# A change to a kernel

A Trainium2 kernel in raw Bass. Each change is traced through the code before it is run; then its result is given, and at the end why.

## The inputs

From the reference program:

~~~python
D_MODEL = 1024
BATCH = 1
SEQ = 256
DEPTH = 1
CONV_WIDTH = 512
CONV_K = 31
HGRN_HEADS = 4
HGRN_DK = 128
HGRN_DV = 128
HGRN_KW = HGRN_HEADS * HGRN_DK
HGRN_VW = HGRN_HEADS * HGRN_DV
CHUNK = 64
MEM_LEN = 256
XA_HEADS = 4
XA_HEAD_DIM = D_MODEL // XA_HEADS
N_GROUPS = 4
EXPERTS_PER_GROUP = 8
N_EXPERTS = N_GROUPS * EXPERTS_PER_GROUP
TOP_K = 2
D_FF = 512
EPS = 1e-6
ROUTER_BIAS_SCALE = 0.01
_COLS = (CONV_WIDTH, CONV_WIDTH, HGRN_KW, HGRN_KW, HGRN_VW, HGRN_VW, D_MODEL, D_MODEL)
IN_COLS = sum(_COLS)
SPLITS = [sum(_COLS[:i]) for i in range(1, len(_COLS))]
DEPTH_2 = 2
GRID_W = 64
CTX_LEN = 256
HEAD_DIM = 64
NA_HEADS = D_MODEL // 2 // HEAD_DIM
NA_WIN_ROWS = 8
NA_WIN_COLS = 16
DIFF_HEAD_DIM = 64
DIFF_V_DIM = 2 * DIFF_HEAD_DIM
DIFF_HEADS = D_MODEL // 2 // DIFF_V_DIM
NA_WIDTH = NA_HEADS * HEAD_DIM
DIFF_QK_WIDTH = DIFF_HEADS * 2 * DIFF_HEAD_DIM
DIFF_V_WIDTH = DIFF_HEADS * DIFF_V_DIM
ATTN_OUT_WIDTH = NA_WIDTH + DIFF_V_WIDTH
CONV_WIDTH_2 = 3
def setup_inputs(seed=0):
    out = dict(first_inputs(seed))
    for name, value in second_inputs(seed + 1).items():
        if name != "x":
            out[name + "_2"] = value
    return out
def setup_inputs(seed=0):
    import zlib
    import numpy as np
    out = dict(_drawn_inputs(seed))
    spreads = {}
    factors = {'norm_mix_g': 2.85,
     'conv_ln_b': 13.709,
     'hgrn_onorm_g': 5.743,
     'norm_xa_g': 8.0,
     'norm_mem_g': 3.864,
     'router_group_b': 64.0,
     'router_expert_b': 21.376,
     'na_rpb_2': 4.899,
     'conv_b': 8.0,
     'conv_ln_g': 8.0,
     'norm_ffn_g': 8.0}
    for name, (base, spread) in spreads.items():
        noise = np.random.default_rng([zlib.crc32(name.encode()), seed]).standard_normal(out[name].shape)
        drawn = base * np.exp(spread * noise) if base else spread * noise
        out[name] = jnp.asarray(drawn.astype(out[name].dtype))
    for name, factor in factors.items():
        out[name] = (out[name] * factor).astype(out[name].dtype)
    return out
~~~

## The kernel

This version passes the check below. Parts that the changes do not touch are left out, as marked.

~~~python
from contextlib import ExitStack
import concourse.bass as bass
from concourse import mybir
F32 = mybir.dt.float32
U32 = mybir.dt.uint32
I32 = mybir.dt.int32
F32R = mybir.dt.float32r
ALU = mybir.AluOpType
ACT = mybir.ActivationFunctionType
AX = mybir.AxisListType
P = 128
T = 256
TT = T // P
D = 1024
KC = D // P
# ... lines 16 to 30 left out
FCHUNK = 256
NCHUNK = FF2 // FCHUNK
NMOD = 9
NAH, HD = 8, 64
DH = 4
GRID = 64
KEYS = 2 * T
EPS = 1e-6
LAM_INIT = 0.2
# ... lines 40 to 51 stand in the diff
U_HGRN, U_MIX = U_CONV + 1, U_CONV + 6
U_XQ, U_XK, U_XV, U_XO = (U_MIX + 4 + 2 * k for k in range(1, 5))
U_MOE = U_XO + 6
def u_mod(m):
    if m < MOD_IN:
        return u_in(m + 2) - 2
    if m < MOD_LEVELS:
# ... lines 59 to 65 stand in the diff
FFN_UNITS = NCHUNK + (NCHUNK + 1) // 2
U_FFN = [0] * 5
EARLY_TILES = 18
EARLY_PIECES = 52
U_QUADS = U_MOE + 6 * PAIRS - 1
U_FFN[0] = U_QUADS + 15 * QUADS
U_FFN[1] = U_FFN[0] + 5
U_ATT = U_FFN[1] + FFN_UNITS + 2
U_ATTO = U_ATT + 6
# ... lines 75 to 81 stand in the diff
Q_FFN = [0, PIECES, 2 * PIECES + KC, 3 * PIECES + KC, 4 * PIECES + 5 * KC]
Q_ATTO, Q_CM = 2 * PIECES, 4 * PIECES + KC
Q_CMO = Q_CM + 3 * KC
Q_END = Q_FFN[4] + PIECES
E_FFN, E_ATTO, E_CMO = (0, 40, 72, 96, 128), 64, 120
R_MIX, R_XA, R_MEM, R_FFN = 0, 8, 16, 24
R_CONVB, R_LNG, R_LNB, R_LB, R_ONORM, R_SUBLN, R_NG2, R_C, R_CCTX, R_END = 32, 36, 40, 44, 52, 53, 54, 102, 110, 118
R2_TAPS, R2_END = 0, TAPS * CC
R3_MODB, R3_CONV2, R3_END = 0, 72, 96
R4_END = 72
SCRATCH = 14336
def program(nc, x_in, mem, params, w_in, conv_w_out, hgrn_w_out, w_mix_out, xa_w_q, xa_w_k, xa_w_v, xa_w_o, norm_ffn_g,
# ... lines 94 to 97 left out
    with ctx:
# ... lines 99 to 102 left out
        with ExitStack() as between:
            x_split, w_split, d_split, h_split = (
                between.enter_context(nc.sbuf_tensor(name, shape, F32R))
                for name, shape in (("x_split", [P, 2, KC, T]), ("w_split", [P, 2, 2, 2, KC, P]), ("d_split", [P, 2, 2, D]),
                                    ("h_split", [P, 2, 2, T])))
        with ExitStack() as between:
            xs, wp, hs = (
                between.enter_context(nc.sbuf_tensor(name, shape, F32R))
                for name, shape in (("xs", [P, KC, 2, T]), ("wp", [P, SLOTS, 2, KC, P]), ("hs", [P, 8, 2, T])))
        with ExitStack() as between:
            _, _, home_0, _, back_r, home_1, y_split = (
                between.enter_context(nc.sbuf_tensor(name, shape, F32R))
                for name, shape in (("until_ht", [P, KC, 2, T]), ("until_home", [P, 2560]), ("home_0", [P, D]), ("until_back", [P, 1280]),
                                    ("back_r", [P, T]), ("home_1", [P, D]), ("y_split", [P, 2, D])))
        with ExitStack() as between:
            _, two_halves, _, in_acc, in_query, o_lo, in_cum, o_hi = (
                between.enter_context(nc.sbuf_tensor(name, shape, F32R))
                for name, shape in (("until_scratch", [P, KC, 2, T]), ("two_halves", [P, 2 * D]), ("until_acc", [P, P]), ("in_acc", [P, D]),
                                    ("in_query", [P, D]), ("o_lo", [P, CC, T]), ("in_cum", [P, D]), ("o_hi", [P, CC, T])))
        with ExitStack() as between:
            _, hi_r, _, ring_r, _, side_r, gate_r = (
                between.enter_context(nc.sbuf_tensor(name, shape, F32R))
# ... lines 125 to 135 left out
        desc = sb("desc", [P, PER_GROUP + 4 * BATCH + EXPERTS + 2 + KC])
        cols = sb("cols", [P, 4, P])
        means = sb("means", [P, 2, P])
        tmp = sb("tmp", [P, 512])
# ... lines 140 to 148 left out
        mod = sb("mod", [P, 2, NMOD, 2, KC])
        mod_scale = sb("mod_scale", [P, 8, KC])
        silu_c = sb("silu_c", [P, KC, 32 + 2 * BATCH - 2])
# ... lines 152 to 157 left out
        lam_in = tmp[:, T:2 * T].rearrange("p (a b) -> p a b", a=4)
        lo = ctx.enter_context(nc.psum_tensor("lo", [P, 4, 512], F32))
        hi = ctx.enter_context(nc.psum_tensor("hi", [P, 4, 512], F32))
        ident, rot = mats[:, 0, :], mats[:, 1, :]
        def part(at, *shape):
            n = 1
            for s in shape:
                n *= s
            v = scratch[:, at:at + n]
            if len(shape) == 1:
                return v
            if len(shape) == 2:
                return v.rearrange("p (a b) -> p a b", a=shape[0])
            return v.rearrange("p (a b c) -> p a b c", a=shape[0], b=shape[1])
# ... lines 172 to 218 left out
        def up_unit(f, s):
            c = s // 2
            if f == 0:
                return U_FFN[0] + c - 8 if c > 7 else U_QUADS + 15 * (c // 2) + 5 * (c % 2)
            return U_FFN[f] + c + 2 * ((c > 4) + (c > 8))
        def down_units(f, p):
            if f == 0:
                return tuple(U_FFN[0] + 3 + j if p == 2 else U_QUADS + 15 * (2 * p + j) + 10 for j in range(2))
            return tuple(U_FFN[f] + (5, 11, 15)[p] + j for j in range(2))
# ... lines 228 to 235 left out
        def source(q):
# ... lines 237 to 240 left out
            if Q_CM <= q < Q_CMO:
                c, j = (q - Q_CM) // 3, (q - Q_CM) % 3
                return four(U_CM + 3 * (c // 4) + j, c)
            if Q_CMO <= q < Q_FFN[4]:
                return four(U_CMO + (q - Q_CMO) // 4, q - Q_CMO)
# ... lines 246 to 303 left out
        def mx_weights(p):
            n, i = (U_CONV, U_HGRN, U_MIX, U_MIX + 1)[p // 4], p % 4
            many = 4 if p < 8 else 2
# ... lines 307 to 309 left out
            return n, w, home[:].rearrange("p (k n) -> p k n", k=many), rest
# ... lines 311 to 327 left out
        cg_sig, upad, acc = part(0, CC, T), part(1024, CC, 286), part(2176, CC, T)
        qT, kT, cum = part(3200, CC, T), part(4224, CC, T), part(5248, CC, T)
        eb = [part(6272, CC, T), part(0, CC, T)]
        qk = [part(7296, CC, T), part(1024, CC, T)]
        grT = part(8320, CC, T)
        vtok = side[:, 1, 0:TT * CW].rearrange("p (t n) -> p t n", t=TT)
        gcT, grT2 = part(9344, KC, T), part(11392, KC, T)
        ST = ht[:, 0:CC, 0:T].rearrange("p h (t s) -> p h t s", t=TT)
        S01 = ht[:, CC:CC + 2, 0:T].rearrange("p a (b s) -> p a b s", b=2)
        oN = part(4224, CC, T)
        reset = part(0, CC * T)
        merged = side[:, 1, :].rearrange("p (c t) -> p c t", c=KC)
        LEVELS = 7
        xq, xk, xv = part(4096, KC, T), part(6144, KC, T), part(0, TT, D)
        xp, xpt, xo = part(2048, XH, TT, T), part(12 * D, 2, 2, T), part(4096, KC, T)
        sg, ub, sq = part(12288, 2, T), part(12800, 2, T), part(13312, 2, T)
        rstd_x, rstd_c = part(13824, T), part(14080, T)
        first_squares, ADDS = sg[:, 0], KC - 2
        lg = part(4096, TT, GROUPS + EXPERTS)
        hg, onehot, weighted = part(0, KC, 2 * PLACES), part(1024, TT, 2, PLACES), part(1280, TT, 2, PLACES)
        ex_sg, ex_h, ex_hT, summed = part(1536, FF), tmp[:], part(2048, 4, 2 * PLACES), part(3584, T)
        place, chosen, count = part(4608, TT, EXPERTS + 2), part(4736, TT, EXPERTS), part(4800, TT, EXPERTS)
        before_me, numbers = part(13440, P), part(13440 + P, PLACES)
        key, spill, tallied = part(4352, EXPERTS), part(4416, EXPERTS), part(3840, EXPERTS)
        by_rank = part(4480, 2 * TT, EXPERTS)
        place_by, comb_by = by_rank[:, 0:TT], by_rank[:, TT:2 * TT]
        beneath, picked, numbered, above = (part(8192 + EXPERTS * k, EXPERTS)[0:EXPERTS] for k in range(4))
        key_col, rank_col = part(8320, 2)[0:EXPERTS, 0:1], part(8320, 2)[0:EXPERTS, 1:2]
        turned_by, in_columns = part(8448, 2 * TT, P)[0:EXPERTS], hi[0:EXPERTS, 2, :].rearrange("p (a t) -> p a t", a=2 * TT)
        count_col, order_row, rank_row = hi[0:EXPERTS, 1, 0:1], hi[:, 1, EXPERTS:2 * EXPERTS], hi[:, 0, 0:EXPERTS]
        in_ranks = hi[:, 3, 0:2 * TT * EXPERTS].rearrange("p (a n) -> p a n", a=2 * TT)
        ahead = part(9216, UNIT)
        dn_w, dn_x = part(5120, UNIT), part(9216, KC, T)
        dn_sg, dn_h = part(11264, 4, T), part(12288, 4, T)
        def turn_of(m):
            return m // BATCH if m < MOD_LEVELS else LEVEL_TURNS + m - MOD_LEVELS
        def first_of(m):
# ... lines 365 to 373 stand in the diff
        row_keys, col_key, col_number = desc[:, ROW_KEYS:COL_KEYS], desc[0:EXPERTS, COL_KEYS:COL_KEYS + 1], desc[0:EXPERTS, COL_KEYS + 1:COL_KEYS + 2]
        moe_gain = desc[:, COL_KEYS + 2:COL_KEYS + 2 + KC]
        qa, kaT, va = part(0, CC, T), part(2048, CC, KEYS), part(6144, 4, CW)
        kept, vb = unit_of(U_ATT + 4), as_rows(U_ATT + 5)[:, 0:2, :].rearrange("p a n -> p (a n)").rearrange("p (c n) -> p c n", c=4)
        kbT = kept[:, 0:CC * KEYS].rearrange("p (h n) -> p h n", h=CC)
        qb = kept[:, 2048:3072].rearrange("p (h n) -> p h n", h=CC)
        ap_, apt = part(12288, 4, KEYS), htpart(3072, 2, 4 * P)
        rawq, rtmp = part(12288, CC, T), part(1024, CC, T)
        dO, dsq = (unit_of(U_ATT + 5)[:, 2048 + 1024 * a:3072 + 1024 * a].rearrange("p (h n) -> p h n", h=CC) for a in range(2))
# ... lines 383 to 387 left out
        xw = part(8192, KC, 2 * T)
        def att_weights(q):
            n, i = U_ATT + q // 4, q % 4
# ... lines 391 to 395 left out
        xT = x[:, :, :].rearrange("p t d -> p (t d)").rearrange("p (c t) -> p c t", c=KC)
# ... lines 397 to 417 left out
        md_copied, md_turned, md_cols, md_scales = (sem("md_" + n) for n in ("copied", "turned", "cols", "scales"))
# ... lines 419 to 421 left out
        ev_half, ev_done, sq_done, st_done, sd_done, rs_done, add_done = (sem(n) for n in ("ev_half", "ev_done", "sq_done", "st_done", "sd_done", "rs_done", "add_done"))
# ... lines 423 to 433 left out
        def _(sp):
# ... lines 435 to 445 left out
            def mod_units(m):
                for j in range(2):
                    whole_unit(u_mod(m) + j, mod_w_2[VECTOR[m], j])
            for j in range(10):
                whole_unit(u_in(j), w_in[j])
                if 1 <= j <= MOD_IN:
                    mod_units(j - 1)
            for m in range(MOD_IN, MOD_LEVELS):
                mod_units(m)
            whole_unit(U_CONV, conv_w_out[0])
            whole_unit(U_HGRN, hgrn_w_out[0])
            mod_units(SINGLE)
            mod_units(SINGLE + 1)
            for u, w in ((U_MIX, w_mix_out), (U_XQ, xa_w_q), (U_XK, xa_w_k), (U_XV, xa_w_v), (U_XO, xa_w_o)):
                for j in range(2):
                    whole_unit(u + j, w[j])
                if u == U_MIX:
                    mod_units(SINGLE + 2)
                    mod_units(SINGLE + 3)
            mod_units(SINGLE + 4)
            mod_units(SINGLE + 5)
# ... lines 467 to 517 left out
            ffn_units(1, 0)
            mod_units(LATE)
            for j in range(6):
                whole_unit(U_ATT + j, attn_w_in_2[j])
            for j in range(2):
                whole_unit(U_ATTO + j, attn_w_out_2[j])
            mod_units(LATE + 1)
            ffn_units(2, 1)
            mod_units(LATE + 2)
            ffn_units(3, 2)
# ... lines 528 to 536 stand in the diff
                sp.dma_start(out[0, t * P:t * P + P, :], xn[:, t, :]).then_inc(out_stored, 16)
            sp.wait_ge(out_stored, 16 * TT)
        @block.gpsimd
        def _(pool):
            pool.wait_ge(x_loaded[1], 16)
            pool.wait_ge(params_loaded, 16)
            for dst, src in ((desc[:, 0:COL_KEYS + 2], k_desc), (moe_gain, norm_ffn_g[0].rearrange("(p c) -> p c", p=P)), (scratch[:, 13440:13440 + P + PLACES], k_rank)):
                pool.dma_start(dst, src).then_inc(consts_loaded, 16)
            pool.dma_start(router_w[:, :, 0:GROUPS], router_group_w[0].rearrange("(p k) n -> p k n", p=P)).then_inc(consts_loaded, 16)
            pool.dma_start(router_w[:, :, GROUPS:], router_expert_w[0].rearrange("(p k) n -> p k n", p=P)).then_inc(consts_loaded, 16)
# ... lines 547 to 559 left out
            def squares_added(use):
                for d in range(1, KC - 1):
# ... lines 562 to 565 left out
                    elif use:
# ... lines 567 to 580 left out
        def _(act):
# ... lines 582 to 584 left out
            def norm_stats(r, src, turned=0, ready=None, squares=xn, halves=range(TT)):
# ... lines 586 to 589 left out
                for t in halves:
                    if r == 0:
                        act.wait_ge(ready[t], 16)
                    elif ready:
# ... lines 594 to 622 left out
            act.activation(silu_c[:, :, 2 * BATCH - 2], col(R_C, KC), ACT.Silu).then_inc(col_math, 1)
            act.activation(silu_c[:, :, 2 * BATCH - 1], col(R_CCTX, KC), ACT.Silu).then_inc(col_math, 1)
            act.activation(lbc[:, 0, :], small[:, 0:CC], ACT.Sigmoid).then_inc(col_math, 1)
            def mod_copied(m):
                wait_used(act, u_mod(m) + 1)
                act.activation(mrow[m], mbank[m], ACT.Copy).then_inc(md_copied, 1)
            def mod_cols(m):
                act.wait_ge(md_turned, turn_of(m) + 1)
                at, size = 2 * KC * VECTOR[first_of(m)], 2 * KC * (m + 1 - first_of(m))
                act.activation(mod[:].rearrange("p l m v c -> p (l m v c)")[:, at:at + size], tbank[m][:, 0:size], ACT.Copy).then_inc(md_cols, 1)
            for j in range(10):
# ... lines 634 to 640 left out
                elif j == 4:
                    act.wait_ge(mix_fk, 1)
                    act.activation(eb[0], qk[0], ACT.Ln).then_inc(mix_ln_f, 1)
                elif j >= 6:
# ... lines 645 to 647 left out
                    act.wait_ge(in_done, 4 * j + 4)
                    dst = (gcT if j < 8 else grT2)[:, 4 * (j % 2):4 * (j % 2) + 4, :]
                    act.activation(dst, lo[:, 2 * (j % 2):2 * (j % 2) + 2, :], ACT.Sigmoid).then_inc(mix_gate, 1)
                if j == 8:
                    act.wait_ge(mix_math, 1)
                    act.activation(eb[0], acc, ACT.Square).then_inc(rms_sq, 1)
                if 4 * j + 6 < IN_PIECES:
                    in_round(4 * j + 6)
            for v in range(1, LEVELS + 4):
# ... lines 657 to 665 stand in the diff
                act.activation(acc[:, c, :], acc[:, c, :], ACT.Silu, scale=col(R_LNG + c), bias=col(R_LNB + c)).then_inc(cn_act, 1)
            def mx_round(p):
                n, w, home, _ = mx_weights(p)
                wait_unit(act, n)
                if p >= 3:
                    act.wait_ge(in_done, IN_PIECES + p - 2)
                act.activation(home, w, ACT.Copy).then_inc(in_hi, 1)
            act.wait_ge(lev_qk, LEVELS + 1)
            act.wait_ge(cn_act, CC)
# ... lines 675 to 679 left out
            mod_copied(MOD_LEVELS - 1)
            act.wait_ge(in_xlo, KC + 1)
            mx_round(2)
            mod_cols(MOD_LEVELS - 1)
# ... lines 684 to 696 left out
            mod_copied(SINGLE)
# ... lines 698 to 700 left out
            mod_copied(SINGLE + 1)
# ... lines 702 to 728 left out
            mod_copied(SINGLE + 2)
# ... lines 730 to 733 left out
            mod_copied(SINGLE + 3)
            act.wait_ge(mem_loaded, 16)
            norm_stats(2, cx, squares=part(8192, TT, D))
# ... lines 737 to 772 left out
            mod_copied(SINGLE + 4)
# ... lines 774 to 776 left out
            act.activation(part(4200, TT, GROUPS), part(4192, TT, GROUPS), ACT.Exp).then_inc(act_out, 1)
# ... lines 778 to 781 left out
            mod_copied(SINGLE + 5)
# ... lines 783 to 832 left out
            for i in range(PAIRS):
                if i == 2:
                    act.wait_ge(md_scales, 1)
                    for c in range(KC):
                        act.wait_ge(un_done, c + 1)
                        act.activation(xs[:, c, 0], u0[:, c], ACT.Identity, bias=mod[:, 0, 0, 1, c:c + 1], scale=1.0).then_inc(xn_hi, 1)
# ... lines 839 to 876 left out
            norm_stats(4, x, squares=part(10240, TT, D), halves=(0,))
            early_piece(EARLY_PIECES - 1, False)
            norm_stats(4, x, squares=part(10240, TT, D), halves=(1,))
# ... lines 880 to 899 left out
            def squares(use, d, e):
                act.wait_ge(ev_done, e + d + 1)
                if d >= 2:
                    act.wait_ge(add_done, ADDS * use + max(1, d - 2))
                elif use:
                    act.wait_ge(add_done, ADDS * use)
                    act.wait_ge(st_done, 2 * use)
                src = cT if use == 0 else xT
# ... lines 908 to 923 left out
            def downs(f, p, use=None, meanwhile=None):
                for d in range(KC):
                    if use is not None:
                        rounded_and_squared(down_q(f, p, 0), use, d, E_FFN[f] + KC * p, meanwhile)
# ... lines 928 to 934 left out
                elif use is not None:
                    deviation(use)
            def ffn(f, use=None, meanwhile=None, between=None):
                for s in range(FTILES):
                    up_tile(f, s)
                    if between:
                        between(s)
                    if s in EARLY:
                        downs(f, EARLY.index(s))
                downs(f, 2, use, meanwhile)
# ... lines 945 to 949 left out
            for tile in range(EARLY_TILES, FTILES):
# ... lines 951 to 957 left out
                if tile == 18:
                    act.wait_ge(fm_turned, 2)
                    act.activation(xT, hi[:, :, :], ACT.Copy).then_inc(fm_copied, 1)
                early_hidden(tile)
                if tile == 18:
                    act.wait_ge(fm_copied, 2)
                    act.activation(un, xT, ACT.Square).then_inc(rms_sq, 1)
                round_next(up_q(0, tile, 1))
            for d in range(KC):
                round_next(down_q(0, 2, d))
                act.wait_ge(piece_done, up_q(0, FTILES - 1, 1) + 1)
                norm_hi(1, d, mod[:, 0, 0, 0], xs[:, d, 0], un[:, d])
                squares(0, d, E_FFN[0] + 4 * KC)
            deviation(0)
            def att_round(q):
                if q % 4 == 0:
                    wait_unit(act, U_ATT + q // 4)
# ... lines 975 to 978 left out
            def context_shifted(d):
# ... lines 980 to 984 left out
                norm_hi(2, d, mod[:, 0, 3, 1], xs[:, d, 1], un[:, d])
            ffn(1, 1, context_shifted)
            for c in range(KC):
                norm_hi(3, c, mod[:, 0, 3, 0], xs[:, c, 0], xw[:, c, 0:T])
            mod_copied(LATE)
# ... lines 990 to 1018 left out
            def att_copy(i):
                kind, _, _ = UNITS[i]
                act.wait_ge(sc_t, XH + i + 1)
                many = 2 if kind == "n" else 1
                act.activation(apt[:, 0:many, :], lo[:, 0:many, :], ACT.Copy).then_inc(sc_pt, 1)
# ... lines 1024 to 1046 left out
            for d in range(KC):
                rounded_and_squared(Q_ATTO, 2, d, E_ATTO)
            deviation(2)
            normed(4, mod[:, 0, 6, 0])
            mod_copied(LATE + 1)
            ffn(2, 3)
            normed(5, mod[:, 1, 0, 0])
            mod_copied(LATE + 2)
            ffn(3, 4)
            normed(6, mod[:, 1, 3, 0])
            mod_copied(LATE + 3)
# ... lines 1058 to 1066 left out
                act.activation(hs[:, c, 0], vm[:, c], ACT.Copy).then_inc(xs_hi, 1)
            for c in range(KC):
                cm_halves(3 * c)
                round_next(Q_CM + 3 * c)
                round_next(Q_CM + 3 * c + 1)
                if c:
                    cm_hidden_hi(c - 1)
                act.wait_ge(cm_u, c + 1)
                act.activation(vm[:, c], ub[:, c % 2], ACT.Copy, scale=col(R3_CONV2 + KC + c, 1, 2)).then_inc(cm_tap, 1)
# ... lines 1076 to 1086 stand in the diff
                    for t in range(TT):
                        c = (d - 1) // 2 * P
                        act.activation(cT[:, d - 1, t * P:t * P + P], lo[:, 2 * t + (d - 1) % 2, c:c + P], ACT.Square,
                                       accum_out=small[:, KC * t + d - 1:KC * t + d]).then_inc(fin_sq, 1)
            ffn(4, None, output_squares)
            link(act.activation(small[:, 82:83], eps[:], ACT.Sqrt))
            output_squares(KC)
            act.wait_ge(act_in, 4)
            act.activation(std[:], ss[:], ACT.Sqrt, bias=eps[:], scale=1.0 / D).then_inc(rms_std, 1)
        @block.tensor
        def _(pe):
# ... lines 1098 to 1147 left out
            def mod_unit(m, j):
                q = m - first_of(m)
                if SINGLE <= m < LATE and j == 0:
                    pe.wait_ge(md_cols, max(turn_of(m - 4), LEVEL_TURNS - 1))
                n = u_mod(m) + j
                wait_unit(pe, n)
                for k in range(4):
                    for c in range(2):
                        for h in range(2):
                            g = 2 * h + k % 2
                            ins = mm(mbank[m][32 * g:32 * g + 32, c * T:c * T + T], silu_c[:, 4 * j + k, 2 * BATCH - 2 - 2 * q:2 * BATCH + 30 - 2 * q],
# ... lines 1159 to 1161 left out
            def mod_product(m):
                for j in range(2):
                    mod_unit(m, j)
            def mod_turn(m):
                pe.wait_ge(md_copied, turn_of(m) + 1)
                n = m + 1 - first_of(m)
                turned = tbank[m][:, 0:2 * KC * n].rearrange("p (q v j h b) -> p j b q h v", q=n, v=2, j=2, h=2)
                for j in range(2):
                    for b in range(2):
                        ins = mm(turned[:, j, b], mrow[m][:, j * T + b * P:j * T + b * P + P], fold[:, 0:4 * n])
                ins.then_inc(md_turned, 1)
            for j in range(10):
# ... lines 1174 to 1193 left out
                if 1 <= j <= MOD_IN:
                    mod_product(j - 1)
# ... lines 1196 to 1205 left out
            mod_product(MOD_IN)
            for v in range(1, LEVELS + 1):
                pe.wait_ge(lev_qk, v)
                if v == 1:
                    pe.wait_ge(mix_gate, 4)
                else:
                    pe.wait_ge(lev_kept, v - 1)
                for h in range(CC):
                    for t in range(TT):
                        z = qk[v % 2][:, h, t * P:t * P + P]
# ... lines 1216 to 1222 stand in the diff
            for h in range(CC):
                ins = mm(lo[:, 0, h * P:h * P + P], qk[0][:, h, 0:P], qk[0][:, h, P:T])
            ins.then_inc(lev_s, 1)
            pe.wait_ge(lev_kept, LEVELS + 2)
            pe.wait_ge(mix_v, 1)
            for h in range(CC):
                o = hi[:, 2 + h // 2, (h % 2) * T:(h % 2 + 1) * T]
                v0, v1 = vtok[:, 0, h * P:h * P + P], vtok[:, 1, h * P:h * P + P]
                mm(o[:, 0:P], v0, ST[:, h, 0, :])
# ... lines 1232 to 1234 left out
            mod_unit(MOD_LEVELS - 1, 1)
# ... lines 1236 to 1264 left out
            mod_turn(MOD_LEVELS - 1)
            pe.wait_ge(rms_sq, 2)
            pe.wait_ge(md_cols, LEVEL_TURNS)
# ... lines 1268 to 1276 left out
            mod_product(SINGLE)
            mod_product(SINGLE + 1)
            mod_turn(SINGLE)
            for p in range(8, MX_PIECES):
                if p in (8, 10):
                    pe.wait_ge(in_xlo, KC + 3 + (p - 8) // 2)
                if p == 12:
                    mod_turn(SINGLE + 1)
# ... lines 1285 to 1304 left out
            mod_product(SINGLE + 2)
            norm(1)
            mod_product(SINGLE + 3)
            mod_turn(SINGLE + 2)
# ... lines 1309 to 1311 left out
            mod_turn(SINGLE + 3)
            norm(2)
            pe.wait_ge(md_cols, turn_of(SINGLE + 3) + 1)
# ... lines 1315 to 1357 left out
            mod_product(SINGLE + 4)
# ... lines 1359 to 1365 left out
            mod_turn(SINGLE + 4)
# ... lines 1367 to 1371 left out
            mod_product(SINGLE + 5)
# ... lines 1373 to 1402 left out
            pe.wait_ge(md_copied, TURNS)
# ... lines 1404 to 1452 left out
            def early_piece(q):
# ... lines 1454 to 1458 left out
                if d is None:
                    if a == 0 and tile % 4 < 2 and u:
                        pe.wait_ge(ev_done, KC * u)
# ... lines 1462 to 1470 left out
                else:
                    pe.wait_ge(h_lo, 4 * u + 4)
                    if d >= 2:
                        pe.wait_ge(ev_done, KC * u + 2 * d - 2)
                n, _, home, rest = early_weights(q)
                frees = q % 12 in (3, 7, 11)
                many = home.shape[1]
                for e in range(1 if d is None else 2):
                    dst, cut = early_bank(q)[:, e], slice(e * P, e * P + P)
                    for k in range(many):
                        rhs = xs[:, k] if d is None else hs[:, (4 * u + k) % 8]
                        last = k == many - 1
# ... lines 1483 to 1501 left out
            for i in range(PAIRS):
# ... lines 1503 to 1505 left out
                if i == 0:
                    mod_turn(SINGLE + 5)
# ... lines 1508 to 1515 left out
                if i == 0:
# ... lines 1517 to 1521 left out
                    pe.wait_ge(md_cols, TURNS)
# ... lines 1523 to 1610 left out
                if k == n - 1:
                    ins.then_inc(piece_done, 1)
            def piece(q, dst, n, rhs, of=step):
                pe.wait_ge(piece_lo, 2 * q + 2)
                for k in range(n):
                    of(q, dst, k, n, rhs)
            def late_product(k, e):
                pe.wait_ge(ev_done, e + 5)
                mod_product(LATE + k)
# ... lines 1620 to 1626 stand in the diff
                    for j in range(3):
                        step(q + j, lo[:, j, :], k, KC, xs)
            def up_tile(f, s, use, stats):
                n = FTILES * (f - 1) + s
                if n >= 2:
                    pe.wait_ge(g_sum, n - 1)
                    pe.wait_ge(u_sum, n - 1)
                if s == 0:
                    pe.wait_ge(g_sum, n)
# ... lines 1636 to 1650 left out
            def down(q, e, d, n, use):
                if e + d >= 4:
                    pe.wait_ge(ev_done, e + d - 3)
# ... lines 1654 to 1659 left out
            def first_two_downs(f, q, e, n):
                pe.wait_ge(h_lo, FTILES * f + FTILES - 1)
                pe.wait_ge(ev_done, e - 2)
# ... lines 1663 to 1669 left out
            def turn_out(d):
                pe.wait_ge(ev_done, E_FFN[4] + 2 * KC + d + 1)
                if d >= 2:
                    pe.wait_ge(fin_sq, TT * (d - 1))
                for t in range(TT):
                    c = d // 2 * P
                    ins = pe.transpose(lo[:, 2 * t + d % 2, c:c + P], xT[:, d, t * P:t * P + P], ident)
                ins.then_inc(fm_turned, 1)
            def downs(f, p, use=None):
                n = PASSES[p][1] - PASSES[p][0]
                if p == 2:
                    first_two_downs(f, down_q(f, p, 0), E_FFN[f] + KC * p, n)
                else:
                    pe.wait_ge(h_lo, FTILES * f + PASSES[p][1])
                for d in range(2 if p == 2 else 0, KC):
                    down(down_q(f, p, 0), E_FFN[f] + KC * p, d, n, use)
# ... lines 1686 to 1694 stand in the diff
                    for d in (KC - 2, KC - 1):
                        turn_out(d)
            def ffn(f, use, before, stats, between=None):
                for s in range(FTILES):
                    up_tile(f, s, use, before)
                    if between:
                        between(s)
                    if s in EARLY:
                        downs(f, EARLY.index(s))
                downs(f, 2, stats)
# ... lines 1705 to 1724 left out
            for d in range(KC):
                q = down_q(0, 2, d)
                if d >= 4:
                    pe.wait_ge(ev_done, 4 * KC + d - 3)
# ... lines 1729 to 1737 left out
            ffn(1, 1, 0, 1)
            def att_first(q, ins):
                if q in (4, 8, 12, 16):
                    ins.then_inc(unit_used[(U_ATT + q // 4 - 1) % RING], 1)
# ... lines 1742 to 1772 left out
            late_product(0, E_FFN[1] + 2 * KC)
# ... lines 1774 to 1779 left out
            pe.wait_ge(md_copied, TURNS + 1)
            for q in range(4, 8):
                att_piece(q, hi[:, q - 4, :], KEYS)
                if q == 5:
                    pe.wait_ge(at_copied, 1)
                    mod_turn(LATE)
            pe.wait_ge(md_cols, TURNS + 1)
# ... lines 1787 to 1821 left out
            def att_turn(i):
# ... lines 1823 to 1825 left out
                for e in range(2 if kind == "n" else 1):
                    for c in range(4):
                        ins = pe.transpose(lo[:, e, c * P:c * P + P], ap_[:, b + e, c * P:c * P + P], ident)
                        if i == len(UNITS) - 2 and e + c == 0:
                            ins.then_inc(unit_used[(U_ATT + 4) % RING], 1)
# ... lines 1831 to 1872 left out
                step(Q_ATTO + 2, hi[:, 2, :], c, KC, hs)
            pe.wait_ge(at_mlo, 3)
            mm(lo[:, 0, 0:1], ident, zero[:], skip_group_check=True).then_inc(unit_used[(U_ATT + 5) % RING], 1)
            for d in range(3):
                for c in range(CC, KC):
                    step(Q_ATTO + d, hi[:, d, :], c, KC, hs)
            squared(2, 0)
            for d in range(3, KC):
                down(Q_ATTO, E_ATTO, d, KC, 2)
# ... lines 1882 to 1888 stand in the diff
            for i in range(3, 3 * KC):
# ... lines 1890 to 1904 stand in the diff
            tt, ts, stt = dve.tensor_tensor, dve.tensor_scalar, dve.scalar_tensor_tensor
            def col(r, n=1, t=0):
                return cols[:, t, r:r + n]
            def rstd_of(r, t):
                dve.wait_ge(norm_std, TT * r + t + 1)
                link(dve.reciprocal(rstd[:, t:t + 1], std[:, t:t + 1]))
            def norm_rows(r, src):
                for t in range(TT):
                    rstd_of(r, t)
# ... lines 1914 to 1970 left out
            for j in range(10):
# ... lines 1972 to 1982 left out
                elif j == 3:
# ... lines 1984 to 1987 left out
                elif j == 4:
# ... lines 1989 to 2194 left out
            ghot, shifted, gexp = part(4184, TT, GROUPS), part(4192, TT, GROUPS), part(4200, TT, GROUPS)
            inside, hot1, hot2, rest = (part(4208 + 16 * k, TT, PER_GROUP) for k in range(4))
            both, prod = part(4272, TT, PER_GROUP), part(4288, TT, PER_GROUP * GROUPS)
# ... lines 2198 to 2268 left out
            link(ts(spill, rank_row, float(ORDERED), float(PLACES // 2), ALU.is_ge, ALU.mult))
            link(tt(key, tallied, spill, ALU.add))
            link(dve.tensor_reduce(small[:, 80:81], key, AX.X, ALU.max))
            ts(small[:, 81:82], small[:, 80:81], float(PLACES), None, ALU.is_gt).then_inc(rt_flag, 1)
            dve.wait_ge(rt_flag, 1)
            dve.tensor_copy(overflow[:], small[:, 81:82]).then_inc(rt_flag, 1)
            dve.wait_ge(rt_mm, 5)
            link(dve.tensor_copy(by_rank, in_ranks))
            def context_rows():
# ... lines 2278 to 2287 stand in the diff
                    if (l, m) == (1, 1):
                        continue
                    ins = stt(mod_scale[:, k, :], mod[:, l, m, v, :], 1.0, col(R_NG2 + (3 * l + j) * KC, KC), ALU.add, ALU.mult)
                ins.then_inc(md_scales, 1)
                dve.wait_ge(md_scales, 1)
                for c in range(KC):
                    stt(u0[:, c], cT[:, c], mod_scale[:, 0, c:c + 1], rstd_c, ALU.mult, ALU.mult).then_inc(un_done, 1)
            x2 = x[:, :, :].rearrange("p t (h n) -> p (t h) n", h=2)
            def expert_places(i):
                many, at = experts_in(i), first_expert(i)
                width = P // many
# ... lines 2299 to 2301 left out
                by_place = (v.rearrange("p t e s -> p t (e s)").rearrange("p t (e s) -> p t e s", e=many) for v in (weighted, onehot))
                tt(*by_place, comb_by[:, :, at:at + many].unsqueeze(3).broadcast_to([P, TT, many, width]), ALU.mult).then_inc(ex_weighted, 1)
# ... lines 2304 to 2342 left out
            def early_added(q, d, bank):
                dve.wait_ge(piece_done, q + 1)
                stt(cT[:, d], bank, mod[:, 0, 2, 1, d:d + 1], cT[:, d], ALU.mult, ALU.add).then_inc(ev_done, 1)
# ... lines 2346 to 2357 left out
            for i in range(PAIRS):
# ... lines 2359 to 2361 left out
                if i == 2:
                    for c in range(KC):
                        dve.wait_ge(xn_hi, c + 1)
                        stt(xs[:, c, 1], u0[:, c], mod[:, 0, 0, 1, c:c + 1], xs[:, c, 0].bitcast(F32), ALU.add, ALU.subtract).then_inc(xn_lo, 1)
# ... lines 2366 to 2433 left out
            early_lo(EARLY_TILES - 1)
            def rest_next(q):
                if follows(q + 3) and (q >= Q_ATTO or q + 3 < Q_ATTO):
                    rest_piece(q + 3)
            def late_cols(k):
                m = VECTOR[LATE + k] - NMOD
                own = mod[:, 1, m, 0, :]
                dve.wait_ge(md_turned, TURNS + k + 1)
                ins = tt(own, tbank[LATE + k][:, 0:KC], cols[:, 3, m * KC:m * KC + KC], ALU.add)
# ... lines 2443 to 2449 stand in the diff
                dve.wait_ge(md_cols, TURNS + k + 1)
            def scaled(dst, src, c, scale, rstd_of_all):
                stt(dst, src[:, c], scale[:, c:c + 1], rstd_of_all, ALU.mult, ALU.mult).then_inc(un_done, 1)
            def norm_lo(use, c, shift, src=un):
                dve.wait_ge(xn_hi, KC * use + c + 1)
                stt(xs[:, c, 1], src[:, c], shift[:, c:c + 1], xs[:, c, 0].bitcast(F32), ALU.add, ALU.subtract).then_inc(xn_lo, 1)
            def inverse(use, dst):
                dve.wait_ge(sd_done, use + 1)
                dve.reciprocal(dst, dst).then_inc(rs_done, 1)
# ... lines 2459 to 2490 left out
            def added(q, e, d, dst, g, late):
                dve.wait_ge(piece_done, q + d + 1)
                if late and d == KC - 1 and e + d + 1 < E_FFN[4] + 3 * KC:
                    stt(dst[:, d], hi[:, d % 4, 0:T], g[:, d:d + 1], dst[:, d], ALU.mult, ALU.add).then_inc(ev_done, 1)
# ... lines 2495 to 2501 left out
                stt(dst[:, d], hi[:, d % 4, T:2 * T], g[:, d:d + 1], dst[:, d], ALU.mult, ALU.add).then_inc(ev_done, 1)
                if late:
                    rest_next(q + d)
            def ffn(f, dst, g, meanwhile=None, between=None):
                for s in range(FTILES):
                    up_tile(f, s)
                    if between:
                        between(s)
                    if s in EARLY:
                        p = EARLY.index(s)
                        for d in range(KC):
                            added(down_q(f, p, 0), E_FFN[f] + KC * p, d, dst, g, False)
                        hidden_lo(f, s)
                for d in range(KC):
                    added(down_q(f, 2, 0), E_FFN[f] + 2 * KC, d, dst, g, True)
                    if meanwhile:
                        meanwhile(d)
            for tile in range(EARLY_TILES, FTILES):
# ... lines 2520 to 2523 left out
                if tile >= 20:
                    for c in range(4 * (tile - 20), 4 * (tile - 19)):
                        scaled(un[:, c], xT, c, mod_scale[:, 1], rstd_x)
# ... lines 2527 to 2530 left out
            for d in range(KC):
                early_added(down_q(0, 2, d), d, hi[:, d % 4, 0:T])
                rest_next(down_q(0, 2, d))
                if d:
                    norm_lo(1, d - 1, mod[:, 0, 0, 0])
            norm_lo(1, KC - 1, mod[:, 0, 0, 0])
            def context_scaled(s):
                if s == 2:
                    inverse(0, rstd_c)
                elif 9 <= s <= 16:
# ... lines 2541 to 2549 left out
            ffn(1, xT, mod[:, 0, 2, 0], first_att_lo, context_scaled)
            inverse(1, rstd_x)
            for c in range(KC + 1):
                if c < KC:
                    scaled(xw[:, c, 0:T], xT, c, mod_scale[:, 2], rstd_x)
                if c:
                    dve.wait_ge(xn_hi, 3 * KC + c)
                    stt(hs[:, c - 1, 0], xw[:, c - 1, 0:T], mod[:, 0, 3, 0, c - 1:c], xs[:, c - 1, 0].bitcast(F32), ALU.add, ALU.subtract).then_inc(at_xlo, 1)
            att_lo(3)
            att_lo(4)
            for c in range(KC):
                stt(hs[:, c, 1], un[:, c], mod[:, 0, 3, 1, c:c + 1], xs[:, c, 1].bitcast(F32), ALU.add, ALU.subtract).then_inc(at_xlo, 1)
# ... lines 2562 to 2566 left out
            for q in range(6, 15):
                att_lo(q)
                if q == 7:
                    late_cols(0)
# ... lines 2571 to 2642 left out
            merged_lo(3, slice(CC, KC))
            rest_piece(Q_ATTO + 3)
            for d in range(KC):
                added(Q_ATTO, E_ATTO, d, xT, mod[:, 0, 5, 0], True)
            inverse(2, rstd_x)
            normed(2 + 2, xT, mod_scale[:, 4], mod[:, 0, 6, 0], rstd_x)
            rest_piece(Q_FFN[2] + 3)
            ffn(2, xT, mod[:, 0, 8, 0])
            late_cols(1)
# ... lines 2652 to 2659 stand in the diff
            def cm_hidden_lo(c):
                dve.wait_ge(xs_hi, 6 + c + 1)
                tt(hs[:, c, 1], vm[:, c], hs[:, c, 0].bitcast(F32), ALU.subtract).then_inc(xs_lo, 1)
            for c in range(KC):
                i = 3 * c
                dve.wait_ge(cm_half, 2 * c + 1)
                tt(sg[:, c % 2], lo[:, i % 4, 0:T], sg[:, c % 2], ALU.add).then_inc(cm_out, 1)
                if c:
                    rest_next(Q_CM + i)
# ... lines 2669 to 2676 left out
                dve.wait_ge(cm_tap, c + 1)
                link(stt(vm[:, c, 1:T], ub[:, c % 2, 0:T - 1], taps[0], vm[:, c, 1:T], ALU.mult, ALU.add))
                link(stt(vm[:, c, 0:T - 1], ub[:, c % 2, 1:T], taps[2], vm[:, c, 0:T - 1], ALU.mult, ALU.add))
                dve.wait_ge(cm_half, 2 * c + 2)
                tt(sg[:, c % 2], lo[:, (i + 2) % 4, 0:T], sg[:, c % 2], ALU.add).then_inc(cm_out, 1)
                dve.wait_ge(cm_out, i + 3)
                tt(vm[:, c], vm[:, c], sg[:, c % 2], ALU.mult).then_inc(cm_v, 1)
                rest_next(Q_CM + i + 2)
            cm_hidden_lo(KC - 1)
# ... lines 2686 to 2695 stand in the diff
            link(dve.reciprocal(rstd[:], std[:]))
            dve.wait_ge(gain_loaded, 32)
            for t in range(TT):
                dst, gain = (v.rearrange("p (j b n) -> p b j n", b=2, n=P) for v in (xn[:, t, :], gate_b[:]))
                for b in range(2):
                    ps = lo[:, 2 * t + b, :].rearrange("p (j n) -> p j n", n=P)
                    stt(dst[:, b], ps, rstd[:, t:t + 1], gain[:, b], ALU.mult, ALU.mult).then_inc(out_ready, 1)
_INS = ['x', 'mem', 'params', 'w_in', 'conv_w_out', 'hgrn_w_out', 'w_mix_out', 'xa_w_q', 'xa_w_k', 'xa_w_v', 'xa_w_o',
        'norm_ffn_g', 'router_group_w', 'router_group_b', 'router_expert_w', 'router_expert_b', 'moe_w_gate', 'moe_w_up',
        'moe_w_down', 'final_norm_g', 'ctx_2', 'mod_w_2', 'ffn_up_2', 'ffn_w_down_2', 'early_down_2', 'attn_w_in_2', 'attn_w_out_2',
        'na_bias_2', 'diff_lambda_2', 'conv_w_in_2', 'conv_w_out_2', 'final_g_2']
def packed(inputs):
# ... lines 2708 to 2718 left out
    mod = np.asarray(inputs["mod_w_2"]).reshape(2, 2, 4, P, NMOD, D).transpose(0, 4, 1, 3, 2, 5)
    of["mod_w_2"] = mod.reshape(VECTORS, 2, P, UNIT)
# ... lines 2721 to 2745 left out
def constants():
# ... lines 2747 to 2765 left out
    desc = np.zeros((P, PER_GROUP + 4 * BATCH + EXPERTS + 2), f)
    desc[:, 0:PER_GROUP] = np.arange(PER_GROUP, 0, -1)
    for q in range(BATCH):
# ... lines 2769 to 2771 left out
    first = PER_GROUP + 4 * BATCH
# ... lines 2773 to 2797 left out
~~~

## The check

Each version is built for the chip and then run in the instruction-level simulator with its race detector on. The run must end, and the outputs must be finite and agree with the reference within bounds. A version can fail by a data race, a semaphore race, a deadlock, NaN or inf, wrong values, a read of memory that it has not written, or a refusal by the build. The simulator fills memory that was never written with NaN and refuses most reads of bytes that still belong to an earlier tile.

## Change 1, to the kernel above

~~~diff
--- before.py
+++ after.py
@@ -40,12 +40,12 @@
 RING = 6
 UNIT = 4096
 VECTORS = 2 * NMOD
-MOD_IN, MOD_LEVELS = 2, 7
+MOD_IN, MOD_LEVELS = 1, 6
 BATCH = 4
 SINGLE, LATE = MOD_LEVELS, MOD_LEVELS + 6
 LEVEL_TURNS = -(-MOD_LEVELS // BATCH)
 TURNS = LEVEL_TURNS + LATE - SINGLE
-VECTOR = (0, 1, 2, 3, 4, 5, 6, 7, 8, 11, 12, 13, 16, 9, 10, 14, 15, 17)
+VECTOR = (0, 1, 2, 3, 4, 5, 6, 7, 8, 12, 13, 16, 9, 10, 11, 14, 15, 17)
 def u_in(j):
     return j + 2 * min(max(j - 1, 0), MOD_IN)
 U_CONV = u_in(10) + 2 * (MOD_LEVELS - MOD_IN)
@@ -59,7 +59,7 @@
         return u_in(10) + 2 * (m - MOD_IN)
     if m < LATE:
         return (U_HGRN + 1, U_HGRN + 3, U_MIX + 2, U_MIX + 4, U_XO + 2, U_XO + 4)[m - SINGLE]
-    return (U_ATT - 2, U_FFN[2] - 2, U_FFN[3] - 2, U_CM - 2, U_FFN[4] - 2)[m - LATE]
+    return (U_ATT - 2, U_FFN[2] - 2, U_FFN[3] - 2, U_CM - 2, U_CMO - 2, U_FFN[4] - 2)[m - LATE]
 FTILES = FF2 // P
 PASSES = ((0, 8), (8, 16), (16, 22))
 EARLY = (8, 16)
@@ -75,7 +75,7 @@
 U_FFN[2] = U_ATTO + 4
 U_FFN[3] = U_FFN[2] + FFN_UNITS + 2
 U_CM = U_FFN[3] + FFN_UNITS + 2
-U_CMO = U_CM + 6
+U_CMO = U_CM + 8
 U_FFN[4] = U_CMO + 4
 PIECES = 2 * FTILES + 3 * KC
 SLOTS = 4
@@ -365,9 +365,9 @@
             return m // BATCH * BATCH if m < MOD_LEVELS else m
         mrow = [(part(13440 + P + PLACES, 2 * T), tmp[:])[turn_of(m) % 2 if m < MOD_LEVELS else (m - SINGLE) % 2] for m in range(LATE)]
         mrow[SINGLE + 4] = part(12288, 2 * T)
-        mrow += [part(13312, 2 * T)] + 4 * [tmp[:]]
-        mbank = [hi[:, m // BATCH % 2, :] for m in range(MOD_LEVELS)] + [lo[:, 1, :], lo[:, 2, :], lo[:, 3, :], lo[:, 2, :], lo[:, 2, :], lo[:, 3, :]] + 5 * [hi[:, 0, :]]
-        tbank = mbank[:LATE] + [lo[:, 0, T:2 * T], hi[:, 1, :], hi[:, 1, :], hi[:, 3, :], hi[:, 1, :]]
+        mrow += [part(13312, 2 * T)] + 5 * [tmp[:]]
+        mbank = [hi[:, m // BATCH % 2, :] for m in range(MOD_LEVELS)] + [lo[:, 1, :], lo[:, 2, :], lo[:, 3, :], lo[:, 2, :], lo[:, 2, :], lo[:, 3, :]] + 4 * [hi[:, 0, :]] + [hi[:, 3, :], hi[:, 0, :]]
+        tbank = mbank[:LATE] + [lo[:, 0, T:2 * T], hi[:, 1, :], hi[:, 1, :], hi[:, 2, :], hi[:, 1, :], hi[:, 1, :]]
         fold = desc[:, PER_GROUP:PER_GROUP + 4 * BATCH]
         ROW_KEYS = PER_GROUP + 4 * BATCH
         COL_KEYS = ROW_KEYS + EXPERTS
@@ -528,9 +528,10 @@
             mod_units(LATE + 3)
             for j in range(6):
                 whole_unit(U_CM + j, conv_w_in_2[j])
+            mod_units(LATE + 4)
             for j in range(2):
                 whole_unit(U_CMO + j, conv_w_out_2[j])
-            mod_units(LATE + 4)
+            mod_units(LATE + 5)
             ffn_units(4, 3)
             for t in range(TT):
                 sp.wait_ge(out_ready, 2 * t + 2)
@@ -657,9 +658,9 @@
                 if v <= LEVELS + 1:
                     act.wait_ge(lev_diff, v)
                     act.activation(eb[v % 2], eb[v % 2], ACT.Exp).then_inc(lev_exp, 1)
-                if v == 4:
+                if v == 6:
                     mod_copied(BATCH - 1)
-                elif v == 6:
+                elif v == 8:
                     mod_cols(BATCH - 1)
             act.wait_ge(mix_math, 2)
             for c in range(CC):
@@ -1076,11 +1077,12 @@
                 cm_halves(3 * c + 2)
                 round_next(Q_CM + 3 * c + 2)
             cm_hidden_hi(KC - 1)
+            mod_copied(LATE + 4)
             for d in range(KC):
                 rounded_and_squared(Q_CMO, 5, d, E_CMO)
             deviation(5)
             normed(7, mod[:, 1, 6, 0])
-            mod_copied(LATE + 4)
+            mod_copied(LATE + 5)
             def output_squares(d):
                 if d:
                     act.wait_ge(fm_turned, 2 + d)
@@ -1216,7 +1218,7 @@
                         ins = mm(blocks(2 * (v % 2))(h, t), z, z)
                 ins.then_inc(lev_s, 1)
                 mod_unit(MOD_IN + (v + 1) // 2, (v + 1) % 2)
-                if v == 5:
+                if v == 6:
                     mod_turn(BATCH - 1)
             pe.wait_ge(lev_qk, LEVELS + 1)
             pe.wait_ge(lev_kept, LEVELS)
@@ -1620,7 +1622,7 @@
                 keep_busy(lo[:, 0], 1)
             def first_three(q, use):
                 if use != 1:
-                    late_product(use - 1, {2: E_ATTO, 3: E_FFN[2] + 2 * KC, 4: E_FFN[3] + 2 * KC, 5: E_CMO}[use])
+                    late_product(use - 1 if use < 5 else 5, {2: E_ATTO, 3: E_FFN[2] + 2 * KC, 4: E_FFN[3] + 2 * KC, 5: E_CMO}[use])
                 pe.wait_ge(piece_lo, 2 * q + 6)
                 for k in range(KC):
                     pe.wait_ge(xn_lo, KC * use + k + 1)
@@ -1686,9 +1688,9 @@
                     if f == 4 and p == 2:
                         turn_out(d - 2)
                 if use is not None:
-                    if f >= 2:
-                        pe.wait_ge(ev_done, E_FFN[f] + KC * p + 6)
-                        mod_turn(LATE + f - 1)
+                    if f == 2:
+                        pe.wait_ge(ev_done, E_FFN[2] + KC * p + 6)
+                        mod_turn(LATE + 1)
                     for d in (KC - 2, KC - 1):
                         squared(use, d)
                 if f == 4 and p == 2:
@@ -1882,7 +1884,7 @@
             for d in (KC - 2, KC - 1):
                 squared(2, d)
             ffn(2, 2, 2, 3)
-            ffn(3, 3, 3, 4)
+            ffn(3, 3, 3, 4, lambda s: mod_turn(LATE + 2) if s == 3 else None)
             pe.wait_ge(u_sum, 3 * FTILES)
             first_three(Q_CM, 4)
             pe.wait_ge(sd_done, 5)
@@ -1890,15 +1892,20 @@
                 if i >= 4:
                     pe.wait_ge(cm_out, i - 3)
                 piece(Q_CM + i, lo[:, i % 4, :], KC, xs)
+            mod_product(LATE + 4)
             mod_turn(LATE + 3)
             pe.wait_ge(xs_lo, 6 + KC)
             for d in range(KC):
+                if d == 2:
+                    pe.wait_ge(md_cols, TURNS + 4)
                 if d == 3:
-                    pe.wait_ge(md_cols, TURNS + 4)
+                    pe.wait_ge(md_copied, TURNS + 5)
                 down(Q_CMO, E_CMO, d, KC, 5)
+            pe.wait_ge(ev_done, E_CMO + 6)
+            mod_turn(LATE + 4)
             for d in (KC - 2, KC - 1):
                 squared(5, d)
-            ffn(4, 5, 5, None, lambda s: mod_turn(LATE + 4) if s == 3 else None)
+            ffn(4, 5, 5, None, lambda s: mod_turn(LATE + 5) if s == 3 else None)
         @block.vector
         def _(dve):
             link = Link(dve, dve_chain)
@@ -2278,10 +2285,10 @@
                 dve.wait_ge(rms_std, 3)
                 link(dve.reciprocal(rstd_c, rstd_c))
                 dve.wait_ge(md_cols, TURNS)
-                for l, v, a, b in ((0, 0, 0, NMOD), (0, 1, 0, NMOD), (1, 0, 2, 5), (1, 0, 7, 8)):
+                for l, v, a, b in ((0, 0, 0, NMOD), (0, 1, 0, NMOD), (1, 0, 3, 5), (1, 0, 7, 8)):
                     m = mod[:, l, a:b, v, :]
                     link(tt(m, m, cols[:, 2 + l, a * KC:b * KC].rearrange("p (m c) -> p m c", c=KC), ALU.add))
-                for l, m, many in ((0, 2, 2), (0, 8, 2), (1, 2, 1)):
+                for l, m, many in ((0, 2, 2), (0, 8, 2)):
                     link(ts(mod[:, l, m, 0:many], mod[:, l, m, 0:many], 0.5, None, ALU.mult))
                 uses = [(0, 0, 1, 1), (0, 0, 1, 0), (0, 1, 4, 0), (0, 1, 4, 1), (0, 2, 7, 0), (1, 0, 1, 0), (1, 1, 4, 0), (1, 2, 7, 0)]
                 for k, (l, j, m, v) in enumerate(uses):
@@ -2443,7 +2450,7 @@
                 if m == 1:
                     link(ins)
                     ins = stt(mod_scale[:, 5, :], own, 1.0, col(R_NG2 + 3 * KC, KC), ALU.add, ALU.mult)
-                if m == 8:
+                if m in (2, 8):
                     link(ins)
                     ins = ts(own, own, 0.5, None, ALU.mult)
                 ins.then_inc(md_cols, 1)
@@ -2652,8 +2659,7 @@
             inverse(3, rstd_x)
             normed(5, xT, mod_scale[:, 5], mod[:, 1, 0, 0], rstd_x)
             rest_piece(Q_FFN[3] + 3)
-            ffn(3, xT, mod[:, 1, 2, 0])
-            late_cols(2)
+            ffn(3, xT, mod[:, 1, 2, 0], None, lambda s: late_cols(2) if s == 4 else None)
             inverse(4, rstd_x)
             normed(6, xT, mod_scale[:, 6], mod[:, 1, 3, 0], rstd_x)
             rest_piece(Q_CM + 3)
@@ -2686,10 +2692,11 @@
             late_cols(3)
             for d in range(KC):
                 added(Q_CMO, E_CMO, d, xT, mod[:, 1, 5, 0], True)
+            late_cols(4)
             inverse(5, rstd_x)
             normed(7, xT, mod_scale[:, 7], mod[:, 1, 6, 0], rstd_x)
             rest_piece(Q_FFN[4] + 3)
-            ffn(4, xT, mod[:, 1, 8, 0], None, lambda s: late_cols(4) if s == 4 else None)
+            ffn(4, xT, mod[:, 1, 8, 0], None, lambda s: late_cols(5) if s == 4 else None)
             dve.wait_ge(fin_sq, TT * KC)
             dve.tensor_reduce(ss[:], small[:, 0:TT * KC].rearrange("p (t d) -> p t d", t=TT), AX.X, ALU.add).then_inc(act_in, 1)
             dve.wait_ge(rms_std, 6)
~~~

### Trace

1. The diff in order.
 - MOD_IN 2→1, MOD_LEVELS 7→6. VECTOR is permuted: vector 11 becomes late and there are now six late vectors.
 - u_mod gains U_CMO - 2, and U_CMO = U_CM + 8.
 - mrow: five `tmp` entries after the first late one. mbank[LATE+4] is hi bank 3. tbank[LATE+3] is hi bank 2, and tbank[LATE+4] and tbank[LATE+5] are hi bank 1.
 - sp loads units of LATE+4 before conv_w_out_2 and those of LATE+5 after it.
 - ACT: the level copies move to v == 6 and v == 8. mod_copied(LATE+4) goes after cm_hidden_hi, mod_copied(LATE+5) after normed(7).
 - PE: mod_turn(BATCH-1) at v == 6, late_product index 5 for use 5, LATE+2 turned in ffn 3 at s == 3, a new mod_product(LATE+4), new waits at d == 2 and 3, mod_turn(LATE+4), and LATE+5 turned in ffn 4.
 - DVE: bias and halving ranges, late_cols(2) at s == 4, late_cols(4), late_cols(5).

2. Numbers. SINGLE = 6, LATE = 12, LEVEL_TURNS = ceil(6/4) = 2, TURNS = 8. turn_of(LATE+k) = 8+k. VECTOR has 18 entries; the late ones are 9, 10, 11, 14, 15, 17, that is level 1 vectors 0, 1, 2, 5, 6, 8. Each of 0..17 occurs once. Biases in context_rows cover 12, 13 and 16 of level 1 through ranges 3..5 and 7..8, and late_cols covers the rest. The halving of vector 2 moves to late_cols by `m in (2, 8)`. Values agree.

3. Units. u_in(1) = 1, u_in(2) = 4, u_mod(0) = 2, u_in(10) = 12, u_mod(1) = 12, u_mod(5) = 20, U_CONV = 22. The sp order gives units 0, 1, 2, 3, 4 and so on, with no gap. At the end come U_CM..+5, LATE+4 in U_CM+6 and +7, U_CMO and +1, then LATE+5 in U_CMO+2 and +3. Units from U_CONV up to the U_CM block move by two ring slots. The helpers that turn a unit into an address are left out; the printed uses go through the unit number.

4. Level loop on PE. mod_product(1) comes first. v=1 gives (2,0), v=2 (2,1), v=4 (3,1), v=6 (4,1), v=7 (5,0), then `mod_unit(MOD_LEVELS - 1, 1)` gives (5,1). All halves are covered. Does the turn at v == 6 deadlock with the copy at ACT's v == 6? ACT's copy needs unit 17, used on PE at v=4, and its exp 6 was already issued; PE signals lev_s for v=6 before the turn. The copy of bank hi 0 follows m=3's last product, while m=4 writes hi 1. No cycle is visible in printed lines.

5. LATE+2. mod_turn at s == 3 of ffn(3) writes hi 1, and late_cols(2) at s == 4 reads it. The first downs come after s = 8 and wait h_lo for 8 tiles, which DVE signals after s == 4 in its own order. The gate mod[:,1,2,0] is first used by those downs, after late_cols(2). This closes.

6. PSUM banks for LATE+3 and LATE+4. The product of LATE+3 is in hi 0. The new product of LATE+4 goes to hi 3. Was hi 3 (d = 7 of ffn 3) read? Pieces of Q_CM wait `xn_lo` for use 4, which needs every column of xT, so yes. mod_turn(LATE+3) writes hi 2. CMO d=2 writes hi 2 after md_cols ≥ 12, which is late_cols(3). CMO d=3 writes hi 3 after md_copied ≥ 13, the copy of LATE+4. mod_turn(LATE+4) writes hi 1 after ev_done ≥ E_CMO+6, so d=5 is evacuated. The banks are ordered.

7. Now the SBUF row these copies use. `mrow += [part(13312, 2 * T)] + 5 * [tmp[:]]` gives index 12 the part and indices 13..17 tmp. So mrow[LATE+3] and mrow[LATE+4] are both tmp. PE now runs, in order:
 - `mod_product(LATE + 4)`
 - `mod_turn(LATE + 3)`, whose matmuls read `mrow[m][:, j * T + b * P:...]`, all 512 columns of tmp.

 ACT runs `cm_hidden_hi(KC - 1)`, then `mod_copied(LATE + 4)`: `wait_used(act, u_mod(m) + 1)` followed by an activation writing mrow[LATE+4] = tmp.

8. Is the ACT write ordered behind the PE read? The wait is for unit U_CMO-1 to be used. The use count belongs to mod_unit(LATE+4, 1), the last part of mod_product(LATE+4), and so does not depend on mod_turn(LATE+3). The exact increment line is left out, but that product is the unit's only printed reader. Could an earlier ACT wait cover it? Earlier waits in that stretch include those for CM pieces and cm_u, fed by pieces that PE issues before the product. The turn's own signal, md_turned ≥ 12, is awaited by DVE in late_cols(3), and nothing ACT awaits before mod_copied(LATE+4) comes after it.

9. Does the turn's wait help? `pe.wait_ge(md_copied, turn_of(m) + 1)` is md_copied ≥ 12, which mod_copied(LATE+3) met long before. It orders the read behind the old write only. Once the product finishes, PE starts four turning matmuls over tmp while ACT is released to overwrite tmp. The Trainium skill's architecture page says the engines run in parallel and synchronise only by semaphores, and calls unsynced access to one memory a hazard. The read and the write of tmp stay unordered.

10. Do the neighbouring pairs share this? LATE+2 is turned at s == 3 of ffn 3, well ahead of LATE+3's product, and LATE+3's copy comes behind normed(6). LATE+4 is turned before squared(5, 6) and squared(5, 7), and LATE+5's copy follows normed(7), which needs those statistics. Only the LATE+3/LATE+4 pair is open.

11. Ring liveness. U_CMO waits for U_CM+2 to be released and U_CMO+1 for U_CM+3; both are consumed before the last CM pieces. U_FFN[4] takes the slot of U_CM+6, freed by the new product. No hang shows.

12. Forecast. Arithmetic, banks and ring order hold up in the printed code. The tmp overwrite is unordered on every schedule, so the race detector should report ACT's write of tmp against PE's reads in mod_turn(LATE+3). Should the overwrite land early, gate vector 14 would also be wrong, but the race comes first.

Verdict before the run: it fails with a data race (chance of passing: 7 in 100).

### Result

The version failed with a data race.

~~~text
RaceCondition: Single-core race (core 0)
WRITE(tmp) without proper synchronization with prior op READ(tmp) which is PE instruction #9903, but this WRITE is only synchronized with PE instructions through #9902.
Prior Instruction I-15871 :  PE Matmult wait:S[md_copied]>=12 out=[dt.float32@hi_set+1024:[[2048, 128], [2, 2], [8, 2]]] in=[dt.float32@desc_set+8:[[66, 128], [1, 4]], dt.float32@tmp_set:[[512, 128], [1, 128]]] start_tensor_calc=True stop_tensor_calc=True tile_size=(128, 128) tile_position=(0, 0) 
Current Instruction I-4170 : ACT Activation wait:S[unit_used4]>=39 out=[dt.float32@tmp_set:[[512, 128], [1, 512]]] in=[dt.float32@hi_set+1536:[[2048, 128], [1, 512]], 0, 1, 0] func=ActivationFunctionType.Copy  update:S[md_copied]++1
~~~

## Trying a fix

Steps 7 to 9 found it: PE #9903 is a matmul of `mod_turn(LATE + 3)` reading `tmp`; ACT's write is `mod_copied(LATE + 4)`, released by unit_used4 >= 39 from the product, through #9902 only. The turn must precede that product.

~~~diff
--- before.py
+++ after.py
@@ -1893,6 +1893,6 @@
                     pe.wait_ge(cm_out, i - 3)
                 piece(Q_CM + i, lo[:, i % 4, :], KC, xs)
+            mod_turn(LATE + 3)
             mod_product(LATE + 4)
-            mod_turn(LATE + 3)
             pe.wait_ge(xs_lo, 6 + KC)
             for d in range(KC):
~~~

The product's last matmul now follows every turning read of `tmp` in PE order, so the unit_used wait on ACT covers them. The turn needs md_copied >= 12, met by a copy ACT makes before the CM rounds, so no cycle arises. It writes hi 2 and the product hi 3, both evacuated before use 4. What remains is a fault hidden in CMO or ffn 4, whose printed waits look complete. Chance of passing: 88 in 100.

The patched version passed the check.

The run confirms that `mod_turn(LATE + 3)` ahead of `mod_product(LATE + 4)` removes the race, and the check reports no second fault; the patched version was not run on a chip. The patch cures the fault and gives up only the product's place before the turn. An ACT wait for `md_turned` ≥ 12 before `mod_copied(LATE + 4)` would be another place to mend; it was not run.

## Why change 1 failed

A semaphore orders only what precedes its increment: the Trainium skill's TensorE page states that matmuls start and complete in program order. Before the change the next late product came in `first_three` of `ffn(4, ...)`, after `mod_turn(LATE + 3)`, so its release also covered the turn's reads.

On a chip the late turning matmuls could read LATE+4's row and corrupt vector 14, which is level 1 vector 5; how often is not run.

The trace in hindsight. Steps 7 to 9 decided it and hold: one `tmp` row for two vectors, an ACT wait met by the product, and a `md_copied` ≥ 12 wait that covers only the old write. Recounted: TURNS = 8, u_mod(3) + 1 = 17, U_CONV = 22, four turning matmuls. Step 8 rested on an increment in left-out lines; the message settles it. The patched version keeps the unit, bank and level-loop changes of steps 3 to 6 and 11, so the check accepts them; their left-out parts are settled only that far.

To carry over. When a product is inserted before a pending read of a staging row that its own result will reuse, check that the next writer waits, directly or through another engine, for something that comes after that read, and not merely for the product.
